# A change to a kernel

A Trainium2 kernel in Tile. Each change is traced through the code before it is run; then its result is given, and at the end why.

## The inputs

From the reference program:

~~~python
D_MODEL = 2048
BATCH = 1
SEQ = 256
DEPTH = 1
DEC_BATCH = 8
DEC_SEQ = 1
PAST_LEN = 2048
PAGE_SIZE = 128
N_META = 16
SSM_WIDTH = D_MODEL // 2
SSM_GROUP = 16
SSM_GROUPS = SSM_WIDTH // SSM_GROUP
SSM_STATE = 64
MLSTM_WIDTH = D_MODEL // 2
MLSTM_HEADS = 4
MLSTM_DK = MLSTM_WIDTH // MLSTM_HEADS
MLSTM_DV = MLSTM_WIDTH // MLSTM_HEADS
CHUNK = 128
D_FF = -(-8 * D_MODEL // (3 * 256)) * 256
EPS = 1e-5
ALPHA = (2 * DEPTH) ** 0.25
BETA = (8 * DEPTH) ** -0.25
N_IN = SSM_WIDTH + 2 * MLSTM_HEADS * MLSTM_DK + MLSTM_HEADS * MLSTM_DV + MLSTM_WIDTH + 2 * MLSTM_HEADS + 2 * D_MODEL
_SPLIT_SIZES = (SSM_WIDTH, MLSTM_HEADS * MLSTM_DK, MLSTM_HEADS * MLSTM_DK, MLSTM_HEADS * MLSTM_DV,
                MLSTM_WIDTH, 2 * MLSTM_HEADS, D_MODEL)
SPLITS = tuple(int(s) for s in np.cumsum(_SPLIT_SIZES))
kernel_name = "hybrid_s5_mlstm_gated_decoder_step"
_first_inputs = setup_inputs
_narrow_inputs = setup_inputs
~~~

## The kernel

This version passes the check below. Parts that the changes do not touch are left out, as marked.

~~~python
from collections import deque
from contextlib import ExitStack
import concourse.bass as bass
import concourse.tile as tile
from concourse import mybir
from concourse.masks import make_identity
from concourse._compat import with_exitstack
F32 = mybir.dt.float32
F32R = mybir.dt.float32r
I32 = mybir.dt.int32
AF = mybir.ActivationFunctionType
OP = mybir.AluOpType
PSUM = bass.MemoryType.PSUM
P = 128
DM = 2048
NMETA = 16
SEQ = 256
NS = 8
LP = NMETA + SEQ
NT = LP + NS
NY = SEQ + NS
H = 4
DK = 256
DFF = 5632
EPS = 1e-5
ALPHA = 2.0 ** 0.25
# ... lines 27 to 33 stand in the diff
        self.first, self.rest = deque(), deque()
        self.credit = [0.0, 0.0]
    def _advance(self, q):
        g = q.popleft()
        try:
            cost = next(g)
        except StopIteration:
            return 0.0
        q.append(g)
        return cost
    def step(self, budget):
        spare = 0.0
        for n, q in enumerate((self.first, self.rest)):
            self.credit[n] = min(self.credit[n] + budget[n] + spare, 2 * sum(budget))
            spare = 0.0
            while q and self.credit[n] > 0:
# ... lines 50 to 57 left out
def hybrid_kernel(ctx: ExitStack, tc: tile.TileContext, x_prompt, x_sample, st_re, st_im, st_c, st_n, st_m,
                  meta, w_in, b_if, a_re, a_im, log_dt, b_re, b_im, c_re, c_im, ssm_d, w_glu, b_glu,
                  w_a_up, mh_gain, w_b_up, w_out, ln1_g, ln1_b, w_gate, w_up, w_down, ln2_g, ln2_b,
                  y_prompt, y_sample, p_re, p_im, p_c, p_n, p_m, s_re, s_im, s_c, s_n, s_m):
    nc = tc.nc
    V, S, G, PE = nc.vector, nc.scalar, nc.gpsimd, nc.tensor
    dma = nc.sync.dma_start
    def f(ap):
        return ap.bitcast(F32)
    def bc(ap, shape):
        return ap.to_broadcast(shape)
    cp = ctx.enter_context(tc.tile_pool(name="cp", bufs=1))
    wp = ctx.enter_context(tc.tile_pool(name="wp", bufs=1))
    big = ctx.enter_context(tc.tile_pool(name="big", bufs=1))
    ps = ctx.enter_context(tc.tile_pool(name="ps", bufs=1, space=PSUM))
    ssm_ctx, ml_ctx = ExitStack(), ExitStack()
    sp = ssm_ctx.enter_context(tc.tile_pool(name="sp", bufs=1))
    mp = ml_ctx.enter_context(tc.tile_pool(name="mp", bufs=1))
    def ax():
# ... lines 77 to 137 stand in the diff
            for j in range(0, kn, HB):
                hi = wp.tile([P, HB, 256], F32R, name="hi", bufs=4)
                lo = wp.tile([P, HB, 256], F32R, name="lo", bufs=4)
                S.copy(hi, raw[:, j:j + HB])
                V.tensor_sub(lo, raw[:, j:j + HB], f(hi))
                his.append(hi)
                los.append(lo)
            for m in range(2):
                ms = slice(m * P, (m + 1) * P)
                for j in range(kn):
                    k, hi, lo = k0 + j, his[j // HB][:, j % HB, ms], los[j // HB][:, j % HB, ms]
                    PE.matmul(acc[m], hi, rh[:, k, n0:], start=k == 0, stop=False)
                    PE.matmul(acc[m], hi, rl[:, k, n0:], start=False, stop=False)
                    PE.matmul(acc[m], lo, rh[:, k, n0:], start=False, stop=k == nk - 1)
            k0 += kn
# ... lines 153 to 348 stand in the diff
                dma(br[:, ri], src[0, 8 * c:8 * c + 8].rearrange("(j g) p c -> (g p) j c", g=2))
            cw = sp.tile([P, 2, 64], F32, name="cw")
            for ri, src in enumerate((c_re, c_im)):
                dma(cw[:, ri], src[0, 8 * c:8 * c + 8].rearrange("g c p -> (g c) p"))
            uh = sp.tile([P, NT], F32R, name="uh", bufs=2)
            ul = sp.tile([P, NT], F32R, name="ul", bufs=2)
            S.copy(uh, u32[:, c])
            G.tensor_tensor(ul, u32[:, c], f(uh), op=OP.subtract)
            bm = sp.tile([P, 2, 2, 4, 16], F32, name="bm", tag="cm")
            for j, co in enumerate((cr, ci)):
                G.tensor_tensor(bm[:, j], br, bc(co[:, None, 4 * c:4 * c + 4, None], [P, 2, 4, 16]), op=OP.mult)
            for g in range(2):
                hs = slice(64 * g, 64 * g + 64)
                G.tensor_tensor(z[hs, 0, :, g], bm[hs, 0, 0], bm[hs, 1, 1], op=OP.subtract)
                G.tensor_tensor(z[hs, 1, :, g], bm[hs, 0, 1], bm[hs, 1, 0], op=OP.add)
            cm = sp.tile([P, 2, P], F32, name="cm")
# ... lines 365 to 368 left out
            px = ax()
# ... lines 370 to 382 left out
            for j in range(4):
# ... lines 384 to 386 left out
                tt = sp.tile([P, 2, LP], F32, name="tt")
# ... lines 388 to 402 left out
                ho = sp.tile([P, 2, NY], F32, name="ho", bufs=5)
# ... lines 404 to 427 left out
            y2 = sp.tile([P, NY], F32, name="y2")
            V.scalar_tensor_tensor(y, u32[:, c, NMETA:], D_[:, c:c + 1], ya[:, :NY], op0=OP.mult, op1=OP.add)
            S.activation(y2, y, AF.Square)
            V.tensor_scalar(y2, y2, 0.044715, 1.0, op0=OP.mult, op1=OP.add)
            G.tensor_tensor(y2, y2, y, op=OP.mult)
            S.activation(y2, y2, AF.Tanh, scale=SQRT_2_PI)
            V.scalar_tensor_tensor(gq[:, c], y2, 1.0, y, op0=OP.add, op1=OP.mult)
            yield 0.9
        for ri, (po, so) in enumerate(((p_re, s_re), (p_im, s_im))):
            px = ax()
            PE.transpose(px[0:32, 0:P], fin[:, ri, 0], ident)
            for t in range(2):
                PE.transpose(px[:, (1 + t) * P:(2 + t) * P],
                             fin[:, ri, 1 + 4 * t:5 + 4 * t].rearrange("p b i -> p (b i)"), ident)
            fo = sp.tile([P, 3, P], F32, name="fo", tag="rot", bufs=NROT)
            S.copy(fo[0:32, 0], px[0:32, 0:P])
            S.copy(fo[:, 1:3], px[:, P:3 * P].rearrange("p (t c) -> p t c", t=2))
# ... lines 445 to 453 stand in the diff
    P1 = mp.tile([P, 256], F32, name="P1")
    V.memset(P1, 0.0)
    P2 = mp.tile([16, P], F32, name="P2")
    V.memset(P2, 0.0)
    VS = mp.tile([24, 258], F32, name="VS")
    V.tensor_copy(VS[:, 256:258], ones24)
    def rsqrt(out, x, t, it):
        V.tensor_single_scalar(it, x.bitcast(I32), 1, op=OP.arith_shift_right)
        V.tensor_scalar(it, it, -1.0, 1597463007.0, op0=OP.mult, op1=OP.add)
        y0 = it.bitcast(F32)
        src = y0
        for _ in range(4):
            V.tensor_mul(t, src, src)
            V.scalar_tensor_tensor(t, t, -0.5, x, op0=OP.mult, op1=OP.mult)
            V.scalar_tensor_tensor(out, t, 1.5, src, op0=OP.add, op1=OP.mult)
            src = out
    def head_norm(h, hn, slots):
# ... lines 471 to 474 left out
        rec, va, tq, rs, scl = (w5[:, j] for j in range(5))
# ... lines 476 to 503 left out
        G.affine_select(W2, W2, pattern=[[1, 16]], compare_op=OP.is_ge, fill=0.0, base=0,
                        channel_multiplier=-1)
# ... lines 506 to 559 left out
    def decode(h, q, k, v, so):
        cst = []
        for b in range(NS):
            t = mp.tile([P, 2, 257], F32, name="cst", bufs=NS)
# ... lines 564 to 572 left out
        k3 = mp.tile([P, 2, 3, NS], F32, name="k3")
# ... lines 574 to 578 left out
        for src, j, same, rest in ((k3[:, :, 0], 0, (0, 2), 1), (v[:, :, LP:NT], 1, (0, 1), 2)):
# ... lines 580 to 612 left out
        for b in range(NS):
# ... lines 614 to 622 left out
            if b == 1:
                pt = ax()
                for c in range(2):
                    for g in range(2):
                        PE.transpose(pt[:, (2 * c + g) * P:(2 * c + g + 1) * P], hn[:, g, c * P:(c + 1) * P], ident)
                sv = so[:, :, 256:].rearrange("p c (g b) -> p c g b", g=2)
                for c in range(2):
                    V.scalar_tensor_tensor(sv[:, c], pt[:, c * 256:(c + 1) * 256].rearrange(
                        "p (g b r) -> p g b r", g=2, r=32)[:, :, :, 0], MG_[:, 2 * h + c:2 * h + c + 1], sv[:, c],
                        op0=OP.mult, op1=OP.mult)
                S.copy(yb[:, 0, 2 * h:2 * h + 2, 256:], so[:, :, 256:])
                V.tensor_sub(yb[:, 1, 2 * h:2 * h + 2, 256:], so[:, :, 256:], f(yb[:, 0, 2 * h:2 * h + 2, 256:]))
            yield 0.65
    def norm_out():
        pn = ax()
        PE.transpose(pn[0:72, 0:P], nnew, ident)
        no = mp.tile([72, P], F32, name="no", tag="nrow")
        V.tensor_copy(no, pn[0:72, 0:P])
# ... lines 641 to 648 stand in the diff
            yield from w(*todo[w].popleft())
        live[w].clear()
    for h in range(H):
        qk = qkv[:, (h % 2) * QKV:(h % 2 + 1) * QKV]
        q = qk[:, 0:2 * NY].rearrange("p (c t) -> p c t", c=2)
        k = qk[:, 2 * NY:2 * NY + 2 * NT].rearrange("p (c t) -> p c t", c=2)
        v = qk[:, 2 * NY + 2 * NT:].rearrange("p (c t) -> p c t", c=2)
        acc = unit(W, 1024 + h * 256, KD, xh, xl, NMETA, budget=BUD)
        for m in range(2):
            S.copy(q[:, m], acc[m])
        acc = unit(W, 2048 + h * 256, KD, xh, xl, budget=BUD)
        for m in range(2):
            S.mul(k[:, m], acc[m], DK ** -0.5)
        acc = unit(W, 3072 + h * 256, KD, xh, xl, budget=BUD)
# ... lines 663 to 668 stand in the diff
        for w in (prompt, decode):
            todo[w].append((h, q, k, v, so))
            if not live[w]:
                live[w].append(1)
                bg.first.append(serial(w))
    mbt = [big.tile([P, 12, NY], F32, name="mbt", tag="mb"), None]
    def mb(c):
        return mbt[c // 12][:, c % 12]
    for i in range(8):
        acc = unit(W, 5128 + DM + i * 256, KD, xh, xl, NMETA, budget=BUD)
        for m in range(2):
            S.activation(mb(2 * i + m), acc[m], AF.Sigmoid)
        if i == 5:
            bg.drain(bg.first)
            mbt[1] = big.tile([P, 4, NY], F32, name="mbu", tag="mb2")
    for _ in norm_out():
        pass
    ml_ctx.close()
    for i in range(8):
        acc = unit(w_b_up[0], i * 256, 8, yb[:, 0], yb[:, 1], budget=BUD)
        for m in range(2):
            V.tensor_mul(mb(2 * i + m), mb(2 * i + m), acc[m])
    sga = big.tile([P, KD, NY], F32, name="sga", tag="sga")
    for i in range(8):
        acc = unit(W, 5128 + i * 256, KD, xh, xl, NMETA, budget=BUD)
        for m in range(2):
            S.activation(sga[:, 2 * i + m], acc[m], AF.Sigmoid)
    bg.drain(bg.rest)
    ssm_ctx.close()
    fp = ctx.enter_context(tc.tile_pool(name="fp", bufs=1))
# ... lines 699 to 703 left out
    for i in range(4):
        acc = unit(w_glu[0], i * 256, 8, gh[:, 0], gh[:, 1])
        for m in range(2):
            c = 2 * i + m
            sg = fp.tile([P, NY], F32, name="sg", bufs=2)
            S.activation(sg, acc[m], AF.Sigmoid, bias=BG_[:, c:c + 1])
            V.scalar_tensor_tensor(sg, gq[:, c], 0.5, sg, op0=OP.mult, op1=OP.mult)
            S.copy(yah[:, 0, c], sg)
            V.tensor_sub(yah[:, 1, c], sg, f(yah[:, 0, c]))
    mh = fp.tile([P, KD, NY], F32R, name="mh", tag="A")
    ml = fp.tile([P, KD, NY], F32R, name="ml", tag="B")
    for i in range(8):
        acc = unit(w_a_up[0], i * 256, 8, yah[:, 0], yah[:, 1])
        for m in range(2):
            c = 2 * i + m
            V.tensor_mul(sga[:, c], sga[:, c], acc[m])
            G.tensor_tensor(mb(c), mb(c), sga[:, c], op=OP.add)
            S.copy(mh[:, c], mb(c))
            V.tensor_sub(ml[:, c], mb(c), f(mh[:, c]))
# ... lines 723 to 728 stand in the diff
        acc = unit(w_out[0], i * 256, KD, mh, ml)
        us = slice(2 * i, 2 * i + 2)
        z = Z[:, us]
        for m in range(2):
            V.scalar_tensor_tensor(z[:, m], f(xh[:, 2 * i + m, NMETA:]), ALPHA, acc[m], op0=OP.mult, op1=OP.add)
        V.scalar_tensor_tensor(z, f(xl[:, us, NMETA:]), ALPHA, z, op0=OP.mult, op1=OP.add)
        if i == 0:
            p0 = ax()
            PE.matmul(p0[:, :NY], onesd, Z[:, 0], start=True, stop=True)
# ... lines 738 to 743 stand in the diff
        else:
# ... lines 745 to 784 stand in the diff
    bst = fp.tile([P, 3, 8, 6], F32, name="bst")
    for half in range(2):
        Hh = fp.tile([P, NH, NY], F32R, name="Hh", tag="A")
# ... lines 788 to 802 stand in the diff
            acc = unit(w_down[0, half * NH * P:(half + 1) * NH * P], i * 256, NH, Hh, Hl)
            us = slice(2 * i, 2 * i + 2)
            z = Z[:, us]
            if not half:
                for m in range(2):
                    V.scalar_tensor_tensor(z[:, m], f(x1h[:, 2 * i + m]), ALPHA, acc[m], op0=OP.mult, op1=OP.add)
                V.scalar_tensor_tensor(z, f(x1l[:, us]), ALPHA, z, op0=OP.mult, op1=OP.add)
                continue
            for m in range(2):
                V.tensor_add(z[:, m], z[:, m], acc[m])
            pz = ax()
            pz2 = ax()
            for j, (t0_, n) in enumerate(TOK):
                o = pz[0:n, 256 * j:] if j < 2 else pz2[0:n]
                for m in range(2):
                    PE.transpose(o[:, m * P:(m + 1) * P], z[:, m, t0_:t0_ + n], ident)
# ... lines 819 to 856 left out
def kernel(**inputs):
# ... lines 858 to 864 left out
    for name in _INS:
        a = _np.ascontiguousarray(inputs[name])
        arrays[f"in_{name}_dram"] = a
        args.append(nc.dram_tensor(f"in_{name}_dram", a.shape, _mybir.dt.from_np(a.dtype), kind="ExternalInput").ap())
    for i, shape in enumerate(_OUTS):
        args.append(nc.dram_tensor(f"out_{i}_dram", shape, F32, kind="ExternalOutput").ap())
# ... lines 871 to 874 left out
~~~

## The check

Each version is built for the chip and then run in the instruction-level simulator with its race detector on. The run must end, and the outputs must be finite and agree with the reference within bounds. A version can fail by a data race, a semaphore race, a deadlock, NaN or inf, wrong values, a read of memory that it has not written, or a refusal by the build. The simulator fills memory that was never written with NaN and refuses most reads of bytes that still belong to an earlier tile. Tile gives a tile its slot at its first write; tiles of one tag take their slots in the order in which the code first writes them, while other ready work may be reordered; a deadlock over slots is found when the kernel is built.

## Change 1, to the kernel above

~~~diff
--- before.py
+++ after.py
@@ -27,7 +27,10 @@
 KD = DM // P
 MAGIC = 12582912.0
 NROT = 3
+NORM = (0, 0, 16)
+NLIN = len(NORM) - 1
 BUD = (1.2, 0.8)
+BUD0 = (1.0, 1.0)
 SQRT_2_PI = 0.7978845608028654
 class Background:
     def __init__(self):
@@ -77,61 +80,19 @@
         return ps.tile([P, 512], F32, name="ax", tag="ax", bufs=3)
     def bu_tile():
         return ps.tile([P, 2, 512], F32, name="bu", tag="bu")
-    xt = [big.tile([P, DM], F32, name=f"xt{j}", tag=t) for j, t in enumerate(("mb", "sga", "yb"))]
-    for j in range(4):
-        cs = slice(j * 512, (j + 1) * 512)
-        dma(xt[0][:NMETA, cs], meta[:, cs])
-        dma(xt[0][NMETA:, cs], x_prompt[0, :P - NMETA, cs])
-        dma(xt[1][:, cs], x_prompt[0, P - NMETA:2 * P - NMETA, cs])
-        dma(xt[2][:NMETA, cs], x_prompt[0, 2 * P - NMETA:, cs])
-        dma(xt[2][NMETA:NMETA + NS, cs], x_sample[:, 0, cs])
     ident = cp.tile([P, P], F32, name="ident")
     make_identity(nc, ident)
-    vrow = sp.tile([64, P], F32, name="vrow", tag="y")
-    V.memset(vrow, 0.0)
-    prow = sp.tile([96, P], F32, name="prow", tag="y2")
-    for j, src in enumerate((a_re, a_im, log_dt)):
-        dma(prow[j * 32:(j + 1) * 32, :], src[0].rearrange("(i g) p -> i (g p)", g=2))
-    r0 = 0
-    for src, n in ((ssm_d, 8), (b_glu, 8), (mh_gain, 8), (ln1_g, 16), (ln1_b, 16)):
-        dma(vrow[r0:r0 + n, :], src[0].rearrange("(r p) -> r p", p=P))
-        r0 += n
-    bif = cp.tile([64, 1], F32, name="bif")
-    V.memset(bif, 0.0)
-    dma(bif[0:H, :], b_if[0, 0:H].rearrange("(h o) -> h o", o=1))
-    dma(bif[32:32 + H, :], b_if[0, H:2 * H].rearrange("(h o) -> h o", o=1))
-    m0 = cp.tile([H, NS], F32, name="m0")
-    dma(m0, st_m[0].rearrange("b h -> h b"))
-    vcol = cp.tile([P, 64], F32, name="vcol")
-    pv = ax()
-    PE.transpose(pv[:, 0:64], vrow, ident[0:64, 0:64])
-    V.tensor_copy(vcol, pv[:, 0:64])
-    D_, BG_, MG_, L1G, L1B = (vcol[:, a:b] for a, b in ((0, 8), (8, 16), (16, 24), (24, 40), (40, 56)))
-    mask24 = cp.tile([24, NS], F32, name="mask24")
-    V.tensor_add(mask24, ident[0:24, 0:8], ident[0:24, 8:16])
-    V.tensor_add(mask24, mask24, ident[0:24, 16:24])
-    ones24 = cp.tile([24, 2], F32, name="ones24")
-    V.memset(ones24, 0.0)
-    V.tensor_reduce(ones24[:, 0:1], ident[0:24, 0:16], axis=mybir.AxisListType.X, op=OP.add)
-    xh = big.tile([P, KD, NT], F32R, name="xh", tag="xh")
-    xl = big.tile([P, KD, NT], F32R, name="xl", tag="xl")
-    for k in range(KD):
-        px = ax()
-        ks = slice(k * P, (k + 1) * P)
-        PE.transpose(px[:, 0:P], xt[0][:, ks], ident)
-        PE.transpose(px[:, P:2 * P], xt[1][:, ks], ident)
-        PE.transpose(px[:, 2 * P:NT], xt[2][:NT - 2 * P, ks], ident[:NT - 2 * P, :NT - 2 * P])
-        S.copy(xh[:, k], px[:, :NT])
-        V.tensor_sub(xl[:, k], px[:, :NT], f(xh[:, k]))
     bg = Background()
     W = w_in[0]
     HB = 2
-    def unit(src, c0, nk, rh, rl, n0=0, budget=None):
+    def unit(src, c0, nk, rh, rl, n0=0, budget=None, acc=None, pre=None):
         n = rh.shape[2] - n0
-        acc = [ps.tile([P, 512], F32, name="acc", tag="acc", bufs=3)[:, :n] for _ in range(2)]
+        acc = acc or [ps.tile([P, 512], F32, name="acc", tag="acc", bufs=3)[:, :n] for _ in range(2)]
         k0 = 0
         while k0 < nk:
             kn = min(4, nk - k0)
+            if pre:
+                pre(k0)
             raw = wp.tile([P, 4, 256], F32, name="raw", bufs=3)
             dma(raw[:, :kn], src[k0 * P:(k0 + kn) * P, c0:c0 + 256].rearrange("(k p) c -> p k c", p=P))
             his, los = [], []
@@ -153,196 +114,263 @@
             if budget:
                 bg.step([x * kn / 4 for x in budget])
         return acc
-    graw = mp.tile([P, KD, 2 * H], F32, name="graw", tag="nrow")
-    dma(graw, W[:, 5120:5120 + 2 * H].rearrange("(k p) c -> p k c", p=P))
-    gpad = big.tile([P, KD, 2, P], F32R, name="gpad", tag="yb")
-    G.memset(f(gpad), 0.0)
-    for a in range(2):
-        S.copy(gpad[:, :, 0, 32 * a:32 * a + H], graw[:, :, H * a:H * a + H])
-        V.tensor_sub(gpad[:, :, 1, 32 * a:32 * a + H], graw[:, :, H * a:H * a + H],
-                     f(gpad[:, :, 0, 32 * a:32 * a + H]))
-    gacc = ps.tile([P, 512], F32, name="acc", tag="acc", bufs=3)
-    for k in range(KD):
-        for n, (w, r) in enumerate(((0, xh), (0, xl), (1, xh))):
-            PE.matmul(gacc[:, :NT], gpad[:, k, w], r[:, k], start=k == 0 and n == 0,
-                      stop=k == KD - 1 and n == 2)
-    gbuf = big.tile([64, 9, NT], F32, name="gbuf", tag="mb")
-    gt = gbuf[:, 8]
-    S.activation(gt, gacc[0:64, :NT], AF.Identity, bias=bif)
-    pf = ax()
-    PE.matmul(pf[0:H, :NT], ident[0:64, 32:32 + H], gt, start=True, stop=True)
-    ig = gt[0:H]
-    fr, e_, l_, q2, fl, Fc, Mx, tA = (gbuf[0:H, j] for j in range(8))
-    V.tensor_copy(fr, pf[0:H, :NT])
-    V.scalar_tensor_tensor(e_, fr, -1.0, fr, op0=OP.mult, op1=OP.min)
-    S.activation(e_, e_, AF.Exp)
-    V.tensor_scalar_add(l_, e_, 2.0)
-    V.reciprocal(l_, l_)
-    V.tensor_mul(l_, l_, e_)
-    V.tensor_mul(q2, l_, l_)
-    V.tensor_scalar_mul(tA, q2, 2.0 / 15)
-    for c in (2.0 / 13, 2.0 / 11, 2.0 / 9, 2.0 / 7, 2.0 / 5, 2.0 / 3):
-        V.scalar_tensor_tensor(tA, tA, c, q2, op0=OP.add, op1=OP.mult)
-    V.scalar_tensor_tensor(tA, tA, 2.0, l_, op0=OP.add, op1=OP.mult)
-    V.scalar_tensor_tensor(fl, fr, 0.0, tA, op0=OP.min, op1=OP.subtract)
-    one4 = mp.tile([H, 1], F32, name="one4")
-    V.memset(one4, 1.0)
-    V.tensor_tensor_scan(Fc[:, :LP], bc(one4, [H, LP]), fl[:, :LP], 0.0, op0=OP.mult, op1=OP.add)
-    V.tensor_tensor_scan(Mx[:, :LP], fl[:, :LP], ig[:, :LP], 0.0, op0=OP.add, op1=OP.max)
-    Bs = e_
-    V.tensor_sub(Bs[:, :LP], ig[:, :LP], Fc[:, :LP])
+    xt = big.tile([P, 2, DM], F32, name="xt", tag="sga")
+    xm = big.tile([NMETA, DM], F32, name="xm", tag="mb")
+    xs = big.tile([NS, DM], F32, name="xs", tag="yb")
+    xh = big.tile([P, KD, NT], F32R, name="xh", tag="xh")
+    xl = big.tile([P, KD, NT], F32R, name="xl", tag="xl")
+    def load_x(k0):
+        cs = slice(k0 * P, (k0 + 4) * P)
+        dma(xt[:, :, cs], x_prompt[0, :, cs].rearrange("(a p) c -> p a c", p=P))
+        if k0 == 0:
+            dma(xm, meta)
+            dma(xs, x_sample[:, 0])
+        for k in range(k0, k0 + 4):
+            px = ax()
+            ks = slice(k * P, (k + 1) * P)
+            PE.transpose(px[:, 0:NMETA], xm[:, ks], ident[0:NMETA, 0:NMETA])
+            for a in range(2):
+                PE.transpose(px[:, NMETA + a * P:NMETA + (a + 1) * P], xt[:, a, ks], ident)
+            PE.transpose(px[:, LP:NT], xs[:, ks], ident[0:NS, 0:NS])
+            S.copy(xh[:, k], px[:, :NT])
+            V.tensor_sub(xl[:, k], px[:, :NT], f(xh[:, k]))
+    vcol = cp.tile([P, 64], F32, name="vcol")
+    D_, BG_, MG_, L1G, L1B = (vcol[:, a:b] for a, b in ((0, 8), (8, 16), (16, 24), (24, 40), (40, 56)))
     RB = mp.tile([H, SEQ + 2 * NS], F32, name="RB")
-    V.tensor_sub(RB[:, :SEQ], Fc[:, NMETA:LP], Mx[:, NMETA:LP])
-    ts_ = tA[:, 0:NS]
-    msn = Mx[:, LP:NT]
-    V.tensor_add(ts_, fl[:, LP:NT], m0)
-    V.tensor_max(msn, ts_, ig[:, LP:NT])
-    V.tensor_sub(ts_, ts_, msn)
-    S.activation(RB[:, SEQ:SEQ + NS], ts_, AF.Exp)
-    V.tensor_sub(ts_, ig[:, LP:NT], msn)
-    S.activation(RB[:, SEQ + NS:], ts_, AF.Exp)
-    em = l_
-    S.activation(em, Mx, AF.Exp, scale=-1.0)
-    dma(p_m[0, 0].rearrange("(h o) -> h o", o=1), Mx[:, LP - 1:LP])
-    dma(s_m[0].rearrange("b h -> h b"), msn)
-    emx = q2[:, 0:256].rearrange("h (b r) -> h b r", r=32)
-    V.tensor_copy(emx, bc(em[:, LP:NT, None], [H, NS, 32]))
-    pc = ax()
-    for j, a in enumerate((Bs[:, 0:P], Bs[:, P:2 * P], Bs[:, 2 * P:LP], em[:, 16:16 + P], em[:, 16 + P:LP],
-                           q2[:, 0:P], q2[:, P:2 * P])):
-        PE.transpose(pc[0:a.shape[1], 4 * j:4 * j + 4], a, ident[0:H, 0:H])
     gc = mp.tile([P, 7, H], F32, name="gc")
-    V.memset(gc[:, 2], 0.0)
-    V.tensor_copy(gc[:, 0:2], pc[:, 0:8].rearrange("p (j h) -> p j h", h=H))
-    V.tensor_copy(gc[0:16, 2], pc[0:16, 8:12])
-    V.tensor_copy(gc[:, 3:7], pc[:, 12:28].rearrange("p (j h) -> p j h", h=H))
-    nrow = mp.tile([64, P], F32, name="nrow")
-    dma(nrow, st_n[0].rearrange("b h (c p) -> (b h c) p", p=P))
-    pn = ax()
-    PE.transpose(pn[:, 0:64], nrow, ident[0:64, 0:64])
     ncol = mp.tile([P, NS, H, 2], F32, name="ncol")
-    V.tensor_copy(ncol, pn[:, 0:64].rearrange("p (b h c) -> p b h c", b=NS, h=H))
     nnew = mp.tile([P, 8 + 64], F32, name="nnew")
-    QKV = 2 * (NY + 2 * NT)
-    prm = sp.tile([P, 96], F32, name="prm")
-    pp = ax()
-    PE.transpose(pp[:, 0:96], prow, ident[0:96, 0:96])
-    V.tensor_copy(prm, pp[:, 0:96])
-    are, aim, ldt = prm[:, 0:32], prm[:, 32:64], prm[:, 64:96]
-    sc = sp.tile([P, 14, 32], F32, name="sc", tag="ho", bufs=5)
-    par = sp.tile([P, 5, 32], F32, name="par")
-    ti32 = sp.tile([P, 32], I32, name="ti32")
-    def exp_(out, x, t, r):
-        V.tensor_scalar(r, x, -87.0, 88.0, op0=OP.max, op1=OP.min)
-        V.tensor_scalar(t, r, 1.4426950408889634, MAGIC, op0=OP.mult, op1=OP.add)
-        V.tensor_scalar_add(t, t, -MAGIC)
-        V.scalar_tensor_tensor(r, t, -0.693359375, r, op0=OP.mult, op1=OP.add)
-        V.scalar_tensor_tensor(r, t, 2.12194440e-4, r, op0=OP.mult, op1=OP.add)
-        V.tensor_scalar_mul(out, r, 1.0 / 5040)
-        for c in (1.0 / 720, 1.0 / 120, 1.0 / 24, 1.0 / 6, 0.5, 1.0):
-            V.scalar_tensor_tensor(out, out, c, r, op0=OP.add, op1=OP.mult)
-        V.tensor_scalar(ti32, t, 127.0, 8388608.0, op0=OP.add, op1=OP.mult)
-        V.scalar_tensor_tensor(out, out, 1.0, ti32.bitcast(F32), op0=OP.add, op1=OP.mult)
-    def c_(i):
-        return sc[:, i]
-    t0, t1, t2, t3 = c_(0), c_(1), c_(2), c_(3)
-    dt_, cs, sn = c_(4), c_(5), c_(6)
-    rr, abr, abi, cr, ci = (par[:, j] for j in range(5))
-    exp_(dt_, ldt, t0, t1)
-    V.tensor_mul(t2, are, dt_)
-    exp_(rr, t2, t0, t1)
-    V.tensor_mul(t3, aim, dt_)
-    V.tensor_scalar(t0, t3, 0.6366197723675814, MAGIC, op0=OP.mult, op1=OP.add)
-    V.tensor_scalar_add(t0, t0, -MAGIC)
-    for c in (-1.5703125, -4.837512969970703125e-4, -7.549789954891882e-8):
-        V.scalar_tensor_tensor(t3, t0, c, t3, op0=OP.mult, op1=OP.add)
-    z_, q_, s_, cq = c_(7), c_(8), c_(9), c_(10)
-    V.tensor_mul(z_, t3, t3)
-    V.tensor_scalar(s_, z_, -1.9515295891e-4, 8.3321608736e-3, op0=OP.mult, op1=OP.add)
-    V.tensor_mul(s_, s_, z_)
-    V.scalar_tensor_tensor(s_, s_, -1.6666654611e-1, z_, op0=OP.add, op1=OP.mult)
-    V.scalar_tensor_tensor(s_, s_, 1.0, t3, op0=OP.add, op1=OP.mult)
-    V.tensor_scalar(cq, z_, 2.443315711809948e-5, -1.388731625493765e-3, op0=OP.mult, op1=OP.add)
-    V.tensor_mul(cq, cq, z_)
-    V.scalar_tensor_tensor(cq, cq, 4.166664568298827e-2, z_, op0=OP.add, op1=OP.mult)
-    V.scalar_tensor_tensor(cq, cq, -0.5, z_, op0=OP.add, op1=OP.mult)
-    V.tensor_scalar_add(cq, cq, 1.0)
-    V.tensor_scalar(q_, t0, 0.25, MAGIC, op0=OP.mult, op1=OP.add)
-    V.tensor_scalar_add(q_, q_, -MAGIC)
-    V.scalar_tensor_tensor(q_, q_, -4.0, t0, op0=OP.mult, op1=OP.add)
-    qa, qc, qs = c_(11), c_(12), c_(13)
-    V.scalar_tensor_tensor(qa, q_, -1.0, q_, op0=OP.mult, op1=OP.max)
-    V.tensor_scalar(qc, qa, -1.0, 1.0, op0=OP.mult, op1=OP.add)
-    V.tensor_scalar(qs, qa, -1.0, 2.0, op0=OP.mult, op1=OP.add)
-    V.tensor_mul(qs, qs, q_)
-    V.tensor_mul(t0, qs, s_)
-    V.tensor_mul(cs, qc, cq)
-    V.tensor_sub(cs, cs, t0)
-    V.tensor_mul(t0, qs, cq)
-    V.tensor_mul(sn, qc, s_)
-    V.tensor_add(sn, sn, t0)
-    V.tensor_mul(abr, rr, cs)
-    V.tensor_mul(abi, rr, sn)
-    V.tensor_mul(t0, are, are)
-    V.tensor_mul(t1, aim, aim)
-    V.tensor_add(t0, t0, t1)
-    V.reciprocal(t0, t0)
-    V.tensor_scalar_add(t1, abr, -1.0)
-    V.tensor_mul(cr, t1, are)
-    V.tensor_mul(t2, abi, aim)
-    V.tensor_add(cr, cr, t2)
-    V.tensor_mul(cr, cr, t0)
-    V.tensor_mul(ci, abi, are)
-    V.tensor_mul(t2, t1, aim)
-    V.tensor_sub(ci, ci, t2)
-    V.tensor_mul(ci, ci, t0)
-    E1 = sp.tile([P, 2, 32, 16], F32, name="E1")
-    E16 = sp.tile([P, 2, 32, 17], F32, name="E16")
-    tm = big.tile([P, 2, 2, 32, 8], F32, name="tm", tag="sga")
-    V.tensor_copy(E1[:, 0, :, 0], cs)
-    V.tensor_copy(E1[:, 1, :, 0], sn)
-    def power(E, a0, n, o0, w):
-        x_, m_ = E[:, :, :, a0:a0 + n], tm[:, :, :, :, :n]
-        for j in range(2):
-            V.tensor_mul(m_[:, j], x_, bc(E[:, j:j + 1, :, w:w + 1], [P, 2, 32, n]))
-        V.tensor_sub(E[:, 0, :, o0:o0 + n], m_[:, 0, 0], m_[:, 1, 1])
-        V.tensor_add(E[:, 1, :, o0:o0 + n], m_[:, 0, 1], m_[:, 1, 0])
-    for n in (1, 2, 4, 8):
-        power(E1, 0, n, n, n - 1)
-    V.memset(E16[:, 0, :, 0:1], 1.0)
-    V.memset(E16[:, 1, :, 0:1], 0.0)
-    V.tensor_copy(E16[:, :, :, 1], E1[:, :, :, 15])
-    for n in (1, 2, 4, 8):
-        power(E16, 1, n, n + 1, n)
-    h0r = sp.tile([P, 2, 2, P], F32, name="h0r", tag="rot", bufs=NROT)
-    for ri, src in enumerate((st_re, st_im)):
-        dma(h0r[:, ri], src[0].rearrange("b (i g) p -> (b i) (g p)", g=2).rearrange("(t r) c -> r t c", r=P))
-    ph = ax()
-    for ri in range(2):
-        for t in range(2):
-            PE.transpose(ph[:, (ri * 2 + t) * P:(ri * 2 + t + 1) * P], h0r[:, ri, t], ident)
-    h0 = sp.tile([P, 2, NS, 32], F32, name="h0", tag="rot", bufs=NROT)
-    S.copy(h0, ph.rearrange("p (r b i) -> p r b i", r=2, b=NS))
-    ah0 = sp.tile([P, 2, NS, 32], F32, name="ah0")
-    hm = sp.tile([P, 2, NS, 32], F32, name="hm", tag="rot", bufs=NROT)
-    for j, (x0, x1, op) in enumerate(((0, 1, OP.subtract), (1, 0, OP.add))):
-        G.tensor_tensor(hm[:, 0], h0[:, x0], bc(abr[:, None, :], [P, NS, 32]), op=OP.mult)
-        G.tensor_tensor(hm[:, 1], h0[:, x1], bc(abi[:, None, :], [P, NS, 32]), op=OP.mult)
-        G.tensor_tensor(ah0[:, j], hm[:, 0], hm[:, 1], op=op)
-    fin = sp.tile([P, 2, 1 + NS, 32], F32, name="fin")
-    z = sp.tile([P, 2, 4, 2, 16], F32, name="z")
-    G.memset(z, 0.0)
-    gm = sp.tile([P, 2], F32, name="gm")
-    V.tensor_reduce(gm[:, 0:1], ident.rearrange("p (j g c) -> p g j c", g=2, c=16)[:, 0],
-                    axis=mybir.AxisListType.XY, op=OP.add)
-    V.tensor_scalar(gm[:, 1:2], gm[:, 0:1], -1.0, 1.0, op0=OP.mult, op1=OP.add)
-    u32 = big.tile([P, 8, NT], F32, name="u32", tag="gq")
-    for i in range(4):
-        acc = unit(W, i * 256, KD, xh, xl)
-        for m in range(2):
-            S.copy(u32[:, 2 * i + m], acc[m])
-    gq = u32[:, :, :NY]
+    mask24 = cp.tile([24, NS], F32, name="mask24")
+    V.tensor_add(mask24, ident[0:24, 0:8], ident[0:24, 8:16])
+    V.tensor_add(mask24, mask24, ident[0:24, 16:24])
+    ones24 = cp.tile([24, 2], F32, name="ones24")
+    V.memset(ones24, 0.0)
+    V.tensor_reduce(ones24[:, 0:1], ident[0:24, 0:16], axis=mybir.AxisListType.X, op=OP.add)
+    def gates():
+        vrow = sp.tile([64, P], F32, name="vrow", tag="y")
+        V.memset(vrow, 0.0)
+        r0 = 0
+        for src, n in ((ssm_d, 8), (b_glu, 8), (mh_gain, 8), (ln1_g, 16), (ln1_b, 16)):
+            dma(vrow[r0:r0 + n, :], src[0].rearrange("(r p) -> r p", p=P))
+            r0 += n
+        bif = cp.tile([64, 1], F32, name="bif")
+        V.memset(bif, 0.0)
+        dma(bif[0:H, :], b_if[0, 0:H].rearrange("(h o) -> h o", o=1))
+        dma(bif[32:32 + H, :], b_if[0, H:2 * H].rearrange("(h o) -> h o", o=1))
+        m0 = cp.tile([H, NS], F32, name="m0")
+        dma(m0, st_m[0].rearrange("b h -> h b"))
+        yield 1.0
+        pv = ax()
+        PE.transpose(pv[:, 0:64], vrow, ident[0:64, 0:64])
+        V.tensor_copy(vcol, pv[:, 0:64])
+        graw = mp.tile([P, KD, 2 * H], F32, name="graw", tag="nrow")
+        dma(graw, W[:, 5120:5120 + 2 * H].rearrange("(k p) c -> p k c", p=P))
+        gpad = big.tile([P, KD, 2, 36], F32R, name="gpad", tag="mb")
+        G.memset(f(gpad), 0.0)
+        for a in range(2):
+            S.copy(gpad[:, :, 0, 32 * a:32 * a + H], graw[:, :, H * a:H * a + H])
+            V.tensor_sub(gpad[:, :, 1, 32 * a:32 * a + H], graw[:, :, H * a:H * a + H],
+                         f(gpad[:, :, 0, 32 * a:32 * a + H]))
+        yield 1
+        gacc = ps.tile([P, 512], F32, name="acc", tag="acc", bufs=3)
+        for k in range(KD):
+            for n, (w, r) in enumerate(((0, xh), (0, xl), (1, xh))):
+                PE.matmul(gacc[0:36, :NT], gpad[:, k, w], r[:, k], start=k == 0 and n == 0,
+                          stop=k == KD - 1 and n == 2)
+        gbuf = big.tile([64, 9, NT], F32, name="gbuf", tag="yb")
+        gt = gbuf[:, 8]
+        S.activation(gt[0:36], gacc[0:36, :NT], AF.Identity, bias=bif[0:36])
+        yield 1
+        pf = ax()
+        PE.matmul(pf[0:H, :NT], ident[0:36, 32:32 + H], gt[0:36], start=True, stop=True)
+        ig = gt[0:H]
+        fr, e_, l_, q2, fl, Fc, Mx, tA = (gbuf[0:H, j] for j in range(8))
+        V.tensor_copy(fr, pf[0:H, :NT])
+        V.scalar_tensor_tensor(e_, fr, -1.0, fr, op0=OP.mult, op1=OP.min)
+        S.activation(e_, e_, AF.Exp)
+        yield 0.5
+        V.tensor_scalar_add(l_, e_, 2.0)
+        V.reciprocal(l_, l_)
+        V.tensor_mul(l_, l_, e_)
+        V.tensor_mul(q2, l_, l_)
+        yield 0.5
+        V.tensor_scalar_mul(tA, q2, 2.0 / 15)
+        for c in (2.0 / 13, 2.0 / 11, 2.0 / 9, 2.0 / 7, 2.0 / 5, 2.0 / 3):
+            V.scalar_tensor_tensor(tA, tA, c, q2, op0=OP.add, op1=OP.mult)
+        yield 0.5
+        V.scalar_tensor_tensor(tA, tA, 2.0, l_, op0=OP.add, op1=OP.mult)
+        V.scalar_tensor_tensor(fl, fr, 0.0, tA, op0=OP.min, op1=OP.subtract)
+        one4 = mp.tile([H, 1], F32, name="one4")
+        V.memset(one4, 1.0)
+        V.tensor_tensor_scan(Fc[:, :LP], bc(one4, [H, LP]), fl[:, :LP], 0.0, op0=OP.mult, op1=OP.add)
+        V.tensor_tensor_scan(Mx[:, :LP], fl[:, :LP], ig[:, :LP], 0.0, op0=OP.add, op1=OP.max)
+        yield 0.5
+        Bs = e_
+        V.tensor_sub(Bs[:, :LP], ig[:, :LP], Fc[:, :LP])
+        V.tensor_sub(RB[:, :SEQ], Fc[:, NMETA:LP], Mx[:, NMETA:LP])
+        ts_ = tA[:, 0:NS]
+        msn = Mx[:, LP:NT]
+        V.tensor_add(ts_, fl[:, LP:NT], m0)
+        V.tensor_max(msn, ts_, ig[:, LP:NT])
+        V.tensor_sub(ts_, ts_, msn)
+        S.activation(RB[:, SEQ:SEQ + NS], ts_, AF.Exp)
+        V.tensor_sub(ts_, ig[:, LP:NT], msn)
+        S.activation(RB[:, SEQ + NS:], ts_, AF.Exp)
+        yield 0.5
+        em = l_
+        S.activation(em, Mx, AF.Exp, scale=-1.0)
+        dma(p_m[0, 0].rearrange("(h o) -> h o", o=1), Mx[:, LP - 1:LP])
+        dma(s_m[0].rearrange("b h -> h b"), msn)
+        emx = q2[:, 0:256].rearrange("h (b r) -> h b r", r=32)
+        V.tensor_copy(emx, bc(em[:, LP:NT, None], [H, NS, 32]))
+        yield 0.5
+        pc = ax()
+        for j, a in enumerate((Bs[:, 0:P], Bs[:, P:2 * P], Bs[:, 2 * P:LP], em[:, 16:16 + P], em[:, 16 + P:LP],
+                               q2[:, 0:P], q2[:, P:2 * P])):
+            PE.transpose(pc[0:a.shape[1], 4 * j:4 * j + 4], a, ident[0:H, 0:H])
+        V.memset(gc[:, 2], 0.0)
+        V.tensor_copy(gc[:, 0:2], pc[:, 0:8].rearrange("p (j h) -> p j h", h=H))
+        V.tensor_copy(gc[0:16, 2], pc[0:16, 8:12])
+        V.tensor_copy(gc[:, 3:7], pc[:, 12:28].rearrange("p (j h) -> p j h", h=H))
+        yield 0.5
+        nrow = mp.tile([64, P], F32, name="nrow")
+        dma(nrow, st_n[0].rearrange("b h (c p) -> (b h c) p", p=P))
+        yield 0.5
+        pn = ax()
+        PE.transpose(pn[:, 0:64], nrow, ident[0:64, 0:64])
+        V.tensor_copy(ncol, pn[:, 0:64].rearrange("p (b h c) -> p b h c", b=NS, h=H))
+        yield 0.5
     def ssm():
+        prow = sp.tile([96, P], F32, name="prow", tag="y2")
+        for j, src in enumerate((a_re, a_im, log_dt)):
+            dma(prow[j * 32:(j + 1) * 32, :], src[0].rearrange("(i g) p -> i (g p)", g=2))
+        yield 0.5
+        prm = sp.tile([P, 96], F32, name="prm")
+        yield 1
+        pp = ax()
+        PE.transpose(pp[:, 0:96], prow, ident[0:96, 0:96])
+        V.tensor_copy(prm, pp[:, 0:96])
+        are, aim, ldt = prm[:, 0:32], prm[:, 32:64], prm[:, 64:96]
+        sc = sp.tile([P, 14, 32], F32, name="sc", tag="ho", bufs=5)
+        par = sp.tile([P, 5, 32], F32, name="par")
+        ti32 = sp.tile([P, 32], I32, name="ti32")
+        def exp_(out, x, t, r):
+            V.tensor_scalar(r, x, -87.0, 88.0, op0=OP.max, op1=OP.min)
+            V.tensor_scalar(t, r, 1.4426950408889634, MAGIC, op0=OP.mult, op1=OP.add)
+            V.tensor_scalar_add(t, t, -MAGIC)
+            V.scalar_tensor_tensor(r, t, -0.693359375, r, op0=OP.mult, op1=OP.add)
+            V.scalar_tensor_tensor(r, t, 2.12194440e-4, r, op0=OP.mult, op1=OP.add)
+            V.tensor_scalar_mul(out, r, 1.0 / 5040)
+            for c in (1.0 / 720, 1.0 / 120, 1.0 / 24, 1.0 / 6, 0.5, 1.0):
+                V.scalar_tensor_tensor(out, out, c, r, op0=OP.add, op1=OP.mult)
+            V.tensor_scalar(ti32, t, 127.0, 8388608.0, op0=OP.add, op1=OP.mult)
+            V.scalar_tensor_tensor(out, out, 1.0, ti32.bitcast(F32), op0=OP.add, op1=OP.mult)
+        def c_(i):
+            return sc[:, i]
+        t0, t1, t2, t3 = c_(0), c_(1), c_(2), c_(3)
+        dt_, cs, sn = c_(4), c_(5), c_(6)
+        rr, abr, abi, cr, ci = (par[:, j] for j in range(5))
+        exp_(dt_, ldt, t0, t1)
+        yield 0.7
+        V.tensor_mul(t2, are, dt_)
+        exp_(rr, t2, t0, t1)
+        yield 0.7
+        V.tensor_mul(t3, aim, dt_)
+        V.tensor_scalar(t0, t3, 0.6366197723675814, MAGIC, op0=OP.mult, op1=OP.add)
+        V.tensor_scalar_add(t0, t0, -MAGIC)
+        for c in (-1.5703125, -4.837512969970703125e-4, -7.549789954891882e-8):
+            V.scalar_tensor_tensor(t3, t0, c, t3, op0=OP.mult, op1=OP.add)
+        yield 0.5
+        z_, q_, s_, cq = c_(7), c_(8), c_(9), c_(10)
+        V.tensor_mul(z_, t3, t3)
+        V.tensor_scalar(s_, z_, -1.9515295891e-4, 8.3321608736e-3, op0=OP.mult, op1=OP.add)
+        V.tensor_mul(s_, s_, z_)
+        V.scalar_tensor_tensor(s_, s_, -1.6666654611e-1, z_, op0=OP.add, op1=OP.mult)
+        V.scalar_tensor_tensor(s_, s_, 1.0, t3, op0=OP.add, op1=OP.mult)
+        V.tensor_scalar(cq, z_, 2.443315711809948e-5, -1.388731625493765e-3, op0=OP.mult, op1=OP.add)
+        V.tensor_mul(cq, cq, z_)
+        V.scalar_tensor_tensor(cq, cq, 4.166664568298827e-2, z_, op0=OP.add, op1=OP.mult)
+        V.scalar_tensor_tensor(cq, cq, -0.5, z_, op0=OP.add, op1=OP.mult)
+        V.tensor_scalar_add(cq, cq, 1.0)
+        yield 0.5
+        V.tensor_scalar(q_, t0, 0.25, MAGIC, op0=OP.mult, op1=OP.add)
+        V.tensor_scalar_add(q_, q_, -MAGIC)
+        V.scalar_tensor_tensor(q_, q_, -4.0, t0, op0=OP.mult, op1=OP.add)
+        qa, qc, qs = c_(11), c_(12), c_(13)
+        V.scalar_tensor_tensor(qa, q_, -1.0, q_, op0=OP.mult, op1=OP.max)
+        V.tensor_scalar(qc, qa, -1.0, 1.0, op0=OP.mult, op1=OP.add)
+        V.tensor_scalar(qs, qa, -1.0, 2.0, op0=OP.mult, op1=OP.add)
+        V.tensor_mul(qs, qs, q_)
+        V.tensor_mul(t0, qs, s_)
+        V.tensor_mul(cs, qc, cq)
+        V.tensor_sub(cs, cs, t0)
+        V.tensor_mul(t0, qs, cq)
+        V.tensor_mul(sn, qc, s_)
+        V.tensor_add(sn, sn, t0)
+        yield 0.5
+        V.tensor_mul(abr, rr, cs)
+        V.tensor_mul(abi, rr, sn)
+        V.tensor_mul(t0, are, are)
+        V.tensor_mul(t1, aim, aim)
+        V.tensor_add(t0, t0, t1)
+        V.reciprocal(t0, t0)
+        yield 0.5
+        V.tensor_scalar_add(t1, abr, -1.0)
+        V.tensor_mul(cr, t1, are)
+        V.tensor_mul(t2, abi, aim)
+        V.tensor_add(cr, cr, t2)
+        V.tensor_mul(cr, cr, t0)
+        V.tensor_mul(ci, abi, are)
+        V.tensor_mul(t2, t1, aim)
+        V.tensor_sub(ci, ci, t2)
+        V.tensor_mul(ci, ci, t0)
+        yield 0.5
+        E1 = sp.tile([P, 2, 32, 16], F32, name="E1")
+        E16 = sp.tile([P, 2, 32, 17], F32, name="E16")
+        tm = big.tile([P, 2, 2, 32, 8], F32, name="tm", tag="mb2")
+        V.tensor_copy(E1[:, 0, :, 0], cs)
+        V.tensor_copy(E1[:, 1, :, 0], sn)
+        def power(E, a0, n, o0, w):
+            x_, m_ = E[:, :, :, a0:a0 + n], tm[:, :, :, :, :n]
+            for j in range(2):
+                V.tensor_mul(m_[:, j], x_, bc(E[:, j:j + 1, :, w:w + 1], [P, 2, 32, n]))
+            V.tensor_sub(E[:, 0, :, o0:o0 + n], m_[:, 0, 0], m_[:, 1, 1])
+            V.tensor_add(E[:, 1, :, o0:o0 + n], m_[:, 0, 1], m_[:, 1, 0])
+        for n in (1, 2, 4, 8):
+            power(E1, 0, n, n, n - 1)
+            yield 0.7
+        V.memset(E16[:, 0, :, 0:1], 1.0)
+        V.memset(E16[:, 1, :, 0:1], 0.0)
+        V.tensor_copy(E16[:, :, :, 1], E1[:, :, :, 15])
+        for n in (1, 2, 4, 8):
+            power(E16, 1, n, n + 1, n)
+            yield 0.7
+        h0r = sp.tile([P, 2, 2, P], F32, name="h0r", tag="rot", bufs=NROT)
+        for ri, src in enumerate((st_re, st_im)):
+            dma(h0r[:, ri], src[0].rearrange("b (i g) p -> (b i) (g p)", g=2).rearrange("(t r) c -> r t c", r=P))
+        yield 0.5
+        ph = ax()
+        for ri in range(2):
+            for t in range(2):
+                PE.transpose(ph[:, (ri * 2 + t) * P:(ri * 2 + t + 1) * P], h0r[:, ri, t], ident)
+        h0 = sp.tile([P, 2, NS, 32], F32, name="h0", tag="rot", bufs=NROT)
+        S.copy(h0, ph.rearrange("p (r b i) -> p r b i", r=2, b=NS))
+        yield 0.5
+        ah0 = sp.tile([P, 2, NS, 32], F32, name="ah0")
+        hm = sp.tile([P, 2, NS, 32], F32, name="hm", tag="rot", bufs=NROT)
+        for j, (x0, x1, op) in enumerate(((0, 1, OP.subtract), (1, 0, OP.add))):
+            G.tensor_tensor(hm[:, 0], h0[:, x0], bc(abr[:, None, :], [P, NS, 32]), op=OP.mult)
+            G.tensor_tensor(hm[:, 1], h0[:, x1], bc(abi[:, None, :], [P, NS, 32]), op=OP.mult)
+            G.tensor_tensor(ah0[:, j], hm[:, 0], hm[:, 1], op=op)
+        yield 0.5
+        fin = sp.tile([P, 2, 1 + NS, 32], F32, name="fin")
+        z = sp.tile([P, 2, 4, 2, 16], F32, name="z")
+        G.memset(z, 0.0)
+        gm = sp.tile([P, 2], F32, name="gm")
+        V.tensor_reduce(gm[:, 0:1], ident.rearrange("p (j g c) -> p g j c", g=2, c=16)[:, 0],
+                        axis=mybir.AxisListType.XY, op=OP.add)
+        V.tensor_scalar(gm[:, 1:2], gm[:, 0:1], -1.0, 1.0, op0=OP.mult, op1=OP.add)
+        yield 0.5
         for c in range(8):
             br = sp.tile([P, 2, 4, 16], F32, name="br")
             for ri, src in enumerate((b_re, b_im)):
@@ -445,9 +473,17 @@
             dma(po[0, 0].rearrange("(i g) p -> i (g p)", g=2), fo[0:32, 0])
             dma(so[0].rearrange("b (i g) p -> (b i) (g p)", g=2).rearrange("(t r) c -> r t c", r=P), fo[:, 1:3])
             yield 0.5
+    bg.first.append(gates())
+    bg.rest.append(ssm())
+    u32 = big.tile([P, 8, NT], F32, name="u32", tag="gq")
+    for i in range(4):
+        acc = unit(W, i * 256, KD, xh, xl, budget=BUD0 if i else None, pre=None if i else load_x)
+        for m in range(2):
+            S.copy(u32[:, 2 * i + m], acc[m])
+    gq = u32[:, :, :NY]
+    QKV = 2 * (NY + 2 * NT)
     qkv = big.tile([P, 2 * QKV + 3 * 256], F32, name="qkv", tag="sga")
-    yb = big.tile([P, 2, 8, NY], F32R, name="yb", tag="yb")
-    sos = [big.tile([P, 4, NY], F32, name="sos", tag=t) for t in ("mb", "mb2")]
+    sos = [None, None]
     Vt = mp.tile([P, 3, 258], F32, name="Vt")
     V.memset(Vt[:, :, 256:258], 1.0)
     Kt = qkv[:, 2 * QKV:].rearrange("p (s k) -> p s k", s=3)
@@ -641,8 +677,6 @@
         dma(p_n[0, 0].rearrange("h (c p) -> (h c) p", p=P), no[0:8])
         dma(s_n[0].rearrange("b h (c p) -> (b h c) p", p=P), no[8:72])
         yield 0.3
-    g_ssm = ssm()
-    bg.rest.append(g_ssm)
     todo, live = {prompt: deque(), decode: deque()}, {prompt: [], decode: []}
     def serial(w):
         while todo[w]:
@@ -663,6 +697,10 @@
         for m in range(2):
             S.copy(v[:, m], acc[m])
         acc = unit(W, 4096 + h * 256, KD, xh, xl, NMETA, budget=BUD)
+        if h % 2 == 0:
+            sos[h // 2] = big.tile([P, 4, NY], F32, name="sos", tag=("mb", "mb2")[h // 2])
+        if h == 0:
+            yb = big.tile([P, 2, 8, NY], F32R, name="yb", tag="yb")
         so = sos[h // 2][:, h % 2 * 2:h % 2 * 2 + 2]
         for m in range(2):
             S.activation(so[:, m], acc[m], AF.Sigmoid)
@@ -723,6 +761,12 @@
     Z = big.tile([P, KD, NY], F32, name="Z", tag="yb")
     onesd = fp.tile([P, P], F32, name="onesd")
     V.memset(onesd, 1.0 / P)
+    NE = NY + 2
+    gdh = big.tile([P, KD, NE], F32R, name="gdh", tag="sga")
+    gdl = fp.tile([P, KD, NE], F32R, name="gdl", tag="C")
+    for j, col in ((NY, L1G), (NY + 1, L1B)):
+        V.tensor_copy(gdh[:, :, j], col)
+        V.tensor_sub(gdl[:, :, j], col, f(gdh[:, :, j]))
     lnt = big.tile([P, 6, 2, NY], F32, name="lnt", tag="mb")
     a1, a2, sq, s0 = lnt[:, 0], lnt[:, 1], lnt[:, 2], lnt[:, 3, 0]
     for i in range(8):
@@ -738,6 +782,11 @@
             S.copy(s0, p0[:, :NY])
         E_ = G if i < 7 else V
         E_.tensor_tensor(z, z, bc(s0[:, None, :], [P, 2, NY]), op=OP.subtract)
+        for m in range(2):
+            c = 2 * i + m
+            S.mul(gdh[:, c, :NY], z[:, m], L1G[:, c:c + 1])
+            V.scalar_tensor_tensor(gdl[:, c, :NY], z[:, m], L1G[:, c:c + 1], f(gdh[:, c, :NY]),
+                                   op0=OP.mult, op1=OP.subtract)
         if i == 0:
             S.activation(a2, z, AF.Square)
             G.tensor_copy(a1, z)
@@ -745,40 +794,57 @@
             S.activation(sq, z, AF.Square)
             E_.tensor_tensor(a1, a1, z, op=OP.add)
             E_.tensor_tensor(a2, a2, sq, op=OP.add)
-    pm = bu_tile()
+    for a in (a1, a2):
+        V.tensor_add(a[:, 0], a[:, 0], a[:, 1])
+    mu, rs, va, tv, nrs = lnt[:, 3, 1], lnt[:, 4, 0], lnt[:, 4, 1], lnt[:, 5, 0], lnt[:, 2, 0]
+    fbu = bu_tile()
+    facc = [unit(w_gate[0], 0, KD, gdh, gdl, acc=[fbu[:, m, :NE] for m in range(2)])]
+    pm = [ax() for _ in range(2)]
     for j, a in enumerate((a1, a2)):
-        for m in range(2):
-            PE.matmul(pm[:, j, :NY], onesd, a[:, m], start=m == 0, stop=m == 1)
-    mu, rs, va, tv = lnt[:, 3, 1], lnt[:, 4, 0], lnt[:, 4, 1], lnt[:, 5, 0]
-    S.mul(mu, pm[:, 0, :NY], P / DM)
+        PE.matmul(pm[j][:, :NY], onesd, a[:, 0], start=True, stop=True)
+    S.mul(mu, pm[0][:, :NY], P / DM)
     V.tensor_mul(tv, mu, mu)
-    V.scalar_tensor_tensor(va, pm[:, 1, :NY], P / DM, tv, op0=OP.mult, op1=OP.subtract)
+    V.scalar_tensor_tensor(va, pm[1][:, :NY], P / DM, tv, op0=OP.mult, op1=OP.subtract)
     V.tensor_scalar(va, va, 0.0, EPS, op0=OP.max, op1=OP.add)
     rsqrt(rs, va, tv, lnt[:, 5, 1].bitcast(I32))
+    V.tensor_scalar_mul(nrs, rs, -1.0)
     x1h = big.tile([P, KD, NY], F32R, name="x1h", tag="xh")
     x1l = big.tile([P, KD, NY], F32R, name="x1l", tag="xl")
-    for c in range(KD):
+    def normalise(c):
         z = Z[:, c]
-        V.tensor_sub(z, z, mu)
-        V.tensor_mul(z, z, rs)
-        S.activation(z, z, AF.Identity, scale=L1G[:, c:c + 1], bias=L1B[:, c:c + 1])
+        G.tensor_tensor(z, z, mu, op=OP.subtract)
+        G.tensor_tensor(z, z, rs, op=OP.mult)
+        if c % 2:
+            S.activation(z, z, AF.Identity, scale=L1G[:, c:c + 1], bias=L1B[:, c:c + 1])
+        else:
+            V.tensor_scalar(z, z, L1G[:, c:c + 1], L1B[:, c:c + 1], op0=OP.mult, op1=OP.add)
         S.copy(x1h[:, c], z)
         V.tensor_sub(x1l[:, c], z, f(x1h[:, c]))
-    gb2 = big.tile([P, 2, DM], F32, name="gb2", tag="sga")
-    gbc, gb_l = gb2[:, 0], gb2[0:5, 1]
-    dma(gbc, bass.AP(tensor=ln2_g.tensor, offset=ln2_g.offset, ap=[[0, P], [1, DM]]))
-    gbr = big.tile([5, DM], F32, name="gbr", tag="mb")
-    for r in range(5):
-        dma(gbr[r:r + 1], (ln2_g if r < 3 else ln2_b))
-    gbs = big.tile([5, DM], F32R, name="gbs", tag="gq")
-    hm5 = fp.tile([5, 2], F32, name="hm5")
-    V.tensor_add(hm5[:, 0:1], ident[0:5, 0:1], ident[0:5, 1:2])
-    V.tensor_add(hm5[:, 0:1], hm5[:, 0:1], ident[0:5, 3:4])
-    V.tensor_scalar(hm5[:, 1:2], hm5[:, 0:1], -1.0, 1.0, op0=OP.mult, op1=OP.add)
-    S.copy(gbs, gbr)
-    V.tensor_sub(gb_l, gbr, f(gbs))
-    V.tensor_scalar(gbr, f(gbs), hm5[:, 0:1], None, op0=OP.mult)
-    V.scalar_tensor_tensor(gbs, gb_l, hm5[:, 1:2], gbr, op0=OP.mult, op1=OP.add)
+    def ffn_pre(acc):
+        wb = fp.tile([P, 2], F32, name="wb", bufs=2)
+        tt = fp.tile([P, 2, NY], F32, name="tt", bufs=2)
+        for m in range(2):
+            S.copy(wb[:, m:m + 1], acc[m][:, NY + 1:])
+            V.scalar_tensor_tensor(tt[:, m], mu, acc[m][:, NY:NY + 1], acc[m][:, :NY], op0=OP.mult, op1=OP.subtract)
+            V.tensor_mul(tt[:, m], tt[:, m], nrs)
+        return tt, wb
+    def ln2_vectors():
+        gb2 = big.tile([P, 2, DM], F32, name="gb2", tag="sga")
+        gbc, gb_l = gb2[:, 0], gb2[0:5, 1]
+        dma(gbc, bass.AP(tensor=ln2_g.tensor, offset=ln2_g.offset, ap=[[0, P], [1, DM]]))
+        gbr = big.tile([5, DM], F32, name="gbr", tag="mb")
+        for r in range(5):
+            dma(gbr[r:r + 1], (ln2_g if r < 3 else ln2_b))
+        gbs = big.tile([5, DM], F32R, name="gbs", tag="gq")
+        hm5 = fp.tile([5, 2], F32, name="hm5")
+        V.tensor_add(hm5[:, 0:1], ident[0:5, 0:1], ident[0:5, 1:2])
+        V.tensor_add(hm5[:, 0:1], hm5[:, 0:1], ident[0:5, 3:4])
+        V.tensor_scalar(hm5[:, 1:2], hm5[:, 0:1], -1.0, 1.0, op0=OP.mult, op1=OP.add)
+        S.copy(gbs, gbr)
+        V.tensor_sub(gb_l, gbr, f(gbs))
+        V.tensor_scalar(gbr, f(gbs), hm5[:, 0:1], None, op0=OP.mult)
+        V.scalar_tensor_tensor(gbs, gb_l, hm5[:, 1:2], gbr, op0=OP.mult, op1=OP.add)
+        return gbc, gbs
     NH = DFF // P // 2
     Zt = None
     TOK = ((0, P), (P, P), (2 * P, NS))
@@ -788,15 +854,30 @@
         Hl = fp.tile([P, NH, NY], F32R, name="Hl", tag="B")
         for i in range(NH // 2):
             c0 = (half * NH + 2 * i) * P
-            acc = unit(w_gate[0], c0, KD, x1h, x1l)
             gt_ = fp.tile([P, 2, NY], F32, name="gt_", bufs=2)
+            if not half and i < NLIN:
+                gacc = facc.pop() if facc else unit(w_gate[0], c0, KD, gdh, gdl)
+                acc = unit(w_up[0], c0, KD, gdh, gdl)
+                tt, wb = ffn_pre(gacc)
+                for m in range(2):
+                    S.activation(gt_[:, m], tt[:, m], AF.Silu, bias=wb[:, m:m + 1])
+                tt, wb = ffn_pre(acc)
+                for m in range(2):
+                    V.scalar_tensor_tensor(gt_[:, m], tt[:, m], wb[:, m:m + 1], gt_[:, m], op0=OP.add, op1=OP.mult)
+                for c in range(NORM[i], NORM[i + 1]):
+                    normalise(c)
+            else:
+                acc = unit(w_gate[0], c0, KD, x1h, x1l)
+                for m in range(2):
+                    S.activation(gt_[:, m], acc[m], AF.Silu)
+                acc = unit(w_up[0], c0, KD, x1h, x1l)
+                for m in range(2):
+                    V.tensor_mul(gt_[:, m], gt_[:, m], acc[m])
             for m in range(2):
-                S.activation(gt_[:, m], acc[m], AF.Silu)
-            acc = unit(w_up[0], c0, KD, x1h, x1l)
-            for m in range(2):
-                V.tensor_mul(gt_[:, m], gt_[:, m], acc[m])
                 S.copy(Hh[:, 2 * i + m], gt_[:, m])
                 V.tensor_sub(Hl[:, 2 * i + m], gt_[:, m], f(Hh[:, 2 * i + m]))
+        if not half:
+            gbc, gbs = ln2_vectors()
         if half:
             Zt = fp.tile([P, 3, DM], F32, name="Zt", tag="C")
         for i in range(8):
~~~

### Trace

1. Hunks in order.
 - Constants: NORM=(0,0,16), NLIN=2, BUD0.
 - Input load: `xt` (tag sga), `xm` (mb) and `xs` (yb), filled per four k-blocks by `load_x`, called through `unit(..., pre=)`. `unit` may also take its own `acc`.
 - Gate work becomes generator `gates()`: gpad narrows to 36 columns (mb), gbuf moves to yb, gacc uses rows 0:36.
 - S5 setup moves into `ssm()`, with tm on mb2.
 - Both generators are queued before the u32 loop; sos and yb are created inside the head loop.
 - Around the w_out loop: gdh (sga) and gdl (fp, C) with NE=266 columns, created before it and filled in it; after it the first gate unit goes into the bu tile; pm becomes two ax tiles; the first two FFN pairs run with LN1 folded in; `normalise` and `ln2_vectors` become functions.

2. `load_x`, trip k0=0: columns 0:512 of xt, all of xm and xs. px receives 0:16 from xm, 16:144 and 144:272 from xt, 272:280 from xs. That is NT=280, every column written, before `S.copy(xh[:, k], px[:, :NT])`. Trip k0=12 covers k=12..15, columns 1536:2048. `pre(k0)` precedes the matmuls that read rh[:, k0..k0+3], and `ident` is built earlier. No unwritten byte is read.

3. Do the generators run far enough before their results are needed? Units i=1..3 make 4 steps each, 12 steps of 1.0. `gates` costs 1+1+1+9×0.5=7.5, so it ends at about step 8, during unit 2. Its gpad (mb) and gbuf (yb) are therefore finished before sos[0] (mb) and yb (yb) are first written, at the end of head 0. The order on mb is xm, gpad, sos, mbt, lnt, gbr; on yb it is xs, gbuf, yb, yah, Z. Each predecessor's last access is traced before its successor's first write.

4. Can `ssm` reach `gq` before `gq = u32[:, :, :NY]`? The setup yields sum to 0.5+1+1.4+2.5+5.6+2.0=13.0. The 12 steps give rest 12, or about 16.5 if the unused credit of the first queue passes over (the end of `step` is left out). At most about 3.5 is left for c=0, whose final yield comes only after the gq write; the body has four j trips whose costs are left out. u32[:, 0] itself is written after unit 0. vcol is written at the second advance of `gates`, long before D_ is read. An early NameError would need c=0 to cost under about 3.5, with four trips inside. Unlikely, not fully closed.

5. tm on mb2: 2·2·32·8·4=4096 B against sos's 4·264·4=4224 B, so the tag does not grow. tm's last use is at about cost 11; sos[1] is first written at h=2. The order tm, sos, mbu holds.

6. Narrow gates: `gacc[0:36, :NT]` with a 36-column stationary operand; bif[0:36] is memset first. Forget rows stand at 32..35, and `ident[0:36, 32:32 + H]` picks exactly those; rows 4..31 are zeros plus zero bias. gacc is the third acc slot beside the unit's two, in its own bank, and is read before the next yield. Values are unchanged.

7. Fold algebra. x1=(z−mu)·rs·g+b, so W·x1 = rs·(W·gz − mu·W·g)+W·b. Column NY holds g and NY+1 holds b, each split into hi and lo. `ffn_pre`: (mu·acc_g − acc)·nrs with nrs=−rs gives rs·(acc − mu·acc_g); wb adds W·b. Subtracting s0 from z leaves LN unchanged. nrs sits in lnt[:, 2, 0], the old sq, whose last read is in the w_out loop.

8. Operand legality. The `scalar_tensor_tensor` in `ffn_pre` reads mu from SBUF, one tensor from PSUM and a PSUM pointer scalar; the Trainium skill's PSUM page allows one PSUM tensor input and does not count pointer scalars. `G.tensor_tensor` in `normalise` touches only SBUF. `S.mul` takes a [P,1] operand as factor; the ScalarE page states that scale may be a per-partition pointer, so the hardware form exists. The 266 output columns fit a bank of 512.

9. Does acc run out of slots at i=1? gacc takes two acc slots, then `unit(w_up...)` wants two more, with bufs=3. The fourth tile's first matmul must wait until one of the two gacc tiles is released, here likely gacc[0] first. Its readers, `S.copy(wb...)` and the `scalar_tensor_tensor`, stand later in the code, but need only gate matmuls, mu, nrs, and wb/tt slots freed by i=0. None needs a w_up result. With ready work reordered, ACT and DVE read gacc[0] while PE waits. The hi/lo splits blocked on their own tags do not hold those reads back. No cycle is found. At i=0 the gate stands in bu, so only two acc slots are wanted.

10. PSUM banks: acc 3, ax 3, bu 2 = 8. bu's earlier user, `ssm`, is drained; pm uses two of three ax.

11. Tags at the end. gdh (17024 B) follows the sga tile, last read in the w_a_up loop. gb2 follows gdh, whose last reader is the w_up unit at i=1, and `ln2_vectors` runs after half 0's loop. gbr follows lnt, last read at i=1. Zt follows gdl in C. `normalise` 0..15 runs at i=1, before x1h is read at i=2 and by w_down. Z is overwritten there, after all gdh reads of it.

12. Space, last phase:
 - big: 35840+12672+4224+17024+16896+8960=95616.
 - wp: 12288+8192+8192=28672. cp: about 900.
 - fp: A and B 46464, C 24576, sg 2112, onesd 512, bst 576, gt_ 4224, tt 4224, small tiles about 100; about 82790.
 - Total: about 207980 of about 212800, leaving about 4800 B for the tail tiles, which are left out. The growth is about 4.4 KB. Not closed, but no overflow shows.

13. Weighing: no certain fault is met. The riskiest new access is the fourth acc tile at i=1, closed by `ffn_pre(gacc)` depending only on finished gate sums. Remaining doubts are the space margin and the slot order. The forecast is that the version passes.

Verdict before the run: it passes the check (chance of passing: 75 in 100).

### Result

The version passed the check.

## Why change 1 passed

A near version deadlocked:

~~~text
DeadlockException: Deadlock detected!
Tile gpad_248 (needed by I-249, InstMemset from kernel.py::169) is waiting for a slot of tag 'mb' of pool 'big' (bufs=1); all of that tag's slots are held by xm_79.
Tile k3_3192 (needed by I-3195, InstMemset from kernel.py::612) is waiting for a slot of tag 'k3' (without tag= or offset=, a tile's tag is its name) of pool 'mp' (bufs=1); all of that tag's slots are held by k3_2177.
Tile nrow_671 (needed by I-672, InstDMACopy from kernel.py::237) is waiting for a slot of tag 'nrow' (without tag= or offset=, a tile's tag is its name) of pool 'mp' (bufs=1); all of that tag's slots are held by graw_246.
[cut]
~~~

From that version to this one:

~~~diff
--- before.py
+++ after.py
@@ -478,5 +478,5 @@
     u32 = big.tile([P, 8, NT], F32, name="u32", tag="gq")
     for i in range(4):
-        acc = unit(W, i * 256, KD, xh, xl, budget=BUD0, pre=None if i else load_x)
+        acc = unit(W, i * 256, KD, xh, xl, budget=BUD0 if i else None, pre=None if i else load_x)
         for m in range(2):
             S.copy(u32[:, 2 * i + m], acc[m])
~~~

The change could most easily have broken where `gates()` is interleaved with `load_x`. The line that keeps it right is `budget=BUD0 if i else None`: unit 0 makes no `bg.step`, so all four `load_x` calls precede the first advance.

In the near version unit 0 steps as well, 1.0 per four k-blocks. The second advance, after k0=4, writes `gpad` on tag mb while `xm` still has reads to come at k0=8 and 12. That is the message's first line: gpad_248, slot held by xm_79. The third advance, after k0=8, traces the `gacc` matmuls over all 16 k, before `load_x(12)` writes `xh` 12 to 15.

The cycle is likely this, since the cut message does not print it. `S.copy(xh[:, 12])` must follow the earlier-traced `gacc` read, which needs `gpad`, which needs `xm` released. That release needs the k=15 transpose, whose fourth `px` of the trip needs one of three ax slots, freed only by such a copy.

The nrow line fits: `graw` is read only by the copies and subtractions that fill `gpad`. The message shows that the one slot of a bufs=1 tag is held by the earlier tile; that the slot is freed only after that tile's last access is how Tile releases a tile, and the message does not print it.

The trace in hindsight. Step 3 decided it: steps begin with unit 1, `gates` costs 7.5 and ends at step 8, and each mb and yb predecessor's last access is traced before its successor's first write. It did not say what `None` for i=0 prevents, nor that `gacc` reads all of `xh`; step 2 checked only the unit's own matmuls. No step that the verdict rests on is found false. Step 3 dates the first write of `yb` too early: at the end of head 0 it is only created, and the printed writes are in `decode`, which is stepped later, so the order on that tag still holds. Steps 4 and 12 rested on left-out lines: the end of `step`, the j-trip costs, the tail tiles. The pass settles step 4's early `gq` read, step 9's slot order and step 12's space for this build. Step 8's operand forms also got through build and simulator; the chip is not run.

To carry over. When one-off work becomes a generator stepped inside a loop that still loads its inputs, check at which step it first writes a bufs=1 tag held by a load tile, and first reads a block not yet loaded.
